# A change to a kernel

A Trainium2 kernel in Tile. Each change is traced through the code before it is run; then its result is given, and at the end why.

## The inputs

From the reference program:

~~~python
D_MODEL = 1024
BATCH = 1
SEQ = 256
DEPTH = 2
GRID_W = 64
CTX_LEN = 256
CHUNK = 64
N_MIXERS = 2
RET_HEADS = 4
RET_QK = D_MODEL
RET_V = 2 * D_MODEL
RET_DK = RET_QK // RET_HEADS
RET_DV = RET_V // RET_HEADS
RET_IN = 2 * RET_QK + 2 * RET_V
GLA_HEADS = 4
GLA_K = D_MODEL // 2
GLA_V = D_MODEL
GLA_DK = GLA_K // GLA_HEADS
GLA_DV = GLA_V // GLA_HEADS
GLA_GATE_RANK = 16
GLA_TAU = 16.0
GLA_IN = 2 * GLA_K + 2 * GLA_V + 2 * GLA_GATE_RANK
D_FF = ((8 * D_MODEL // 3 + 255) // 256) * 256
N_EXPERTS = 8
TOP_K = 2
D_FF_EXPERT = 7 * D_MODEL // 2
ROPE_BASE = 10000.0
EPS = 1e-6
N_RET = (DEPTH + 1) // 2
N_GLA = DEPTH // 2
kernel_name = 'hybrid_retention_gla_moe_prefix_dit'
_drawn_inputs = setup_inputs
def setup_inputs(seed: int = 0) -> dict:
    key = jax.random.key(seed)
    keys = iter(jax.random.split(key, 32))
    f32 = jnp.float32
    d = D_MODEL
    def nrm(shape, scale):
        return jax.random.normal(next(keys), shape, f32) * scale
    base_decay = jnp.log(-jnp.log1p(-(2.0 ** (-5.0 - jnp.arange(RET_HEADS, dtype=f32)))))
    return {
        'x': nrm((BATCH, SEQ, d), 1.0),
        'c': nrm((BATCH, d), 1.0),
        'ctx': nrm((BATCH, CTX_LEN, d), 1.0),
        'c_ctx': nrm((d,), 1.0),
        'ada_w': nrm((DEPTH, d, 6 * d), 0.5 * d ** -0.5),
        'ada_b': nrm((DEPTH, 6 * d), 0.02),
        'norm_mix_g': 1.0 + nrm((DEPTH, d), 0.02),
        'norm_ffn_g': 1.0 + nrm((DEPTH, d), 0.02),
        'final_g': 1.0 + nrm((d,), 0.02),
        'ret_w_in': nrm((N_RET, d, RET_IN), d ** -0.5),
        'ret_log_decay': base_decay[None, None, :] + nrm((N_RET, 2, RET_HEADS), 0.1),
        'ret_gn_w': 1.0 + nrm((N_RET, RET_V), 0.02),
        'ret_gn_b': nrm((N_RET, RET_V), 0.02),
        'ret_w_out': nrm((N_RET, RET_V, d), RET_V ** -0.5),
        'gla_w_in': nrm((N_GLA, d, GLA_IN), d ** -0.5),
        'gla_w_gate_up': nrm((N_GLA, 2, GLA_GATE_RANK, GLA_K), GLA_GATE_RANK ** -0.5),
        'gla_b_gate': nrm((N_GLA, 2, GLA_K), 0.1),
        'gla_norm_g': 1.0 + nrm((N_GLA, GLA_V), 0.02),
        'gla_w_out': nrm((N_GLA, GLA_V, d), GLA_V ** -0.5),
        'ffn_w_gate': nrm((N_RET, d, D_FF), d ** -0.5),
        'ffn_w_up': nrm((N_RET, d, D_FF), d ** -0.5),
        'ffn_w_down': nrm((N_RET, D_FF, d), D_FF ** -0.5),
        'moe_w_router': nrm((N_GLA, d, N_EXPERTS), d ** -0.5),
        'moe_w_gate': nrm((N_GLA, N_EXPERTS, d, D_FF_EXPERT), d ** -0.5),
        'moe_w_up': nrm((N_GLA, N_EXPERTS, d, D_FF_EXPERT), d ** -0.5),
        'moe_w_down': nrm((N_GLA, N_EXPERTS, D_FF_EXPERT, d), D_FF_EXPERT ** -0.5),
    }
def setup_inputs(seed=0):
    import zlib
    import numpy as np
    out = dict(_drawn_inputs(seed))
    spreads = {}
    factors = {'norm_mix_g': 3.826,
     'norm_ffn_g': 4.301,
     'final_g': 3.003,
     'ret_gn_w': 8.0,
     'ret_gn_b': 8.0,
     'gla_b_gate': 5.438,
     'gla_norm_g': 8.0}
    for name, (base, spread) in spreads.items():
        noise = np.random.default_rng([zlib.crc32(name.encode()), seed]).standard_normal(out[name].shape)
        drawn = base * np.exp(spread * noise) if base else spread * noise
        out[name] = jnp.asarray(drawn.astype(out[name].dtype))
    for name, factor in factors.items():
        out[name] = (out[name] * factor).astype(out[name].dtype)
    return out
~~~

## The kernel

This version passes the check below. Parts that the changes do not touch are left out, as marked.

~~~python
from contextlib import ExitStack
from itertools import chain
import concourse.bass as bass
import concourse.tile as tile
from concourse import mybir
from concourse._compat import with_exitstack
F32 = mybir.dt.float32
F32R = mybir.dt.float32r
AF = mybir.ActivationFunctionType
OP = mybir.AluOpType
P = 128
D = 1024
KT = D // P
NTOK = 512
DFF = 2816
EPS = 1e-6
BUFS = {"raw": 3, "wlo": 3, "whi": 4}
STREAMS = ((0, slice(256, 512)), (1, slice(0, 256)))
@with_exitstack
def tile_hybrid(ctx: ExitStack, tc: tile.TileContext, a, out):
    nc = tc.nc
    cp = ctx.enter_context(tc.tile_pool(name="cp", bufs=1))
    wp = ctx.enter_context(tc.tile_pool(name="wp", bufs=3))
    state = {"pieces": 2}
    def held(ends=None):
        order = ExitStack()
        for ins in ends or state.get("hold", ()):
            order.enter_context(tc.issue_after(ins))
        return order
    def slot(kind, dt=F32R):
        n = state[kind] = state.get(kind, 0) + 1
        pool, more = state.get("more", {}).get(kind, (None, 0))
        where = next(state["plan"][kind], None) if "plan" in state else None
# ... lines 34 to 40 left out
    def wraw(src):
        k = src.shape[1]
        v = slot("raw", F32)[:, :k * src.shape[2]].rearrange("p (k n) -> p k n", k=k)
        nc.sync.dma_start(v, src)
        return v
    def wsplit(src):
        if state.get("ready"):
            return state["ready"].pop(0)
        raw = wraw(src)
        k, n = src.shape[1:]
        hi, lo = (slot(kind)[:, :k * n].rearrange("p (k n) -> p k n", k=k) for kind in ("whi", "wlo"))
        with held():
            step = k // state["pieces"]
            for ks in (slice(i, i + step) for i in range(0, k, step)):
                nc.scalar.copy(hi[:, ks], raw[:, ks])
                nc.vector.tensor_sub(lo[:, ks], raw[:, ks], hi[:, ks].bitcast(F32))
# ... lines 57 to 60 left out
        nc.tensor.matmul(ps, lh, rh, start=first, stop=False)
        nc.tensor.matmul(ps, lh, rl, start=False, stop=False)
        nc.tensor.matmul(ps, ll, rh, start=False, stop=last)
    tp = ctx.enter_context(tc.tile_pool(name="tp", bufs=3))
    pro = ExitStack()
    pr = pro.enter_context(tc.tile_pool(name="pr", bufs=1, reuse_waits="tile"))
    tokens = [pr.tile([P, 2, D], F32, name=n) for n in ("tok_ctx", "tok_lat")]
    base = cp.tile([P, 131], F32, name="base")
    junk = pr.tile([P, D], F32, name="junk")
# ... lines 70 to 84 left out
    nc.scalar.dma_start(ld, a["ret_log_decay"][0].unsqueeze(0).to_broadcast([P, 2, 4]))
# ... lines 86 to 90 left out
    nc.vector.memset(inv, 1.0 / D)
# ... lines 92 to 97 left out
    hl = ap.tile([P, KT, NTOK], F32R, tag="hl", name="hl")
    vecT = cp.tile([P, 128], F32, name="vecT")
    wrt = cp.tile([P, KT, 8], F32, name="wrt")
# ... lines 101 to 103 left out
    mods = [cp.tile([P, 48, 2], F32, name=f"mod{i}") for i in range(2)]
    def new_ps(name="ps", bufs=None, tag="ps"):
        return state["pp"].tile([P, 512], F32, tag=tag, name=name, bufs=bufs or state["banks"])
    def gain(layer, which, base_col, A=None, ks=slice(0, KT)):
        A = A or cp.tile([P, KT, 2], F32, name=f"A{layer}{which}")
        n = ks.stop - ks.start
        g = vecT[:, base_col + ks.start:base_col + ks.stop].unsqueeze(2).to_broadcast([P, n, 2])
        sc = mods[layer][:, which * 24 + 8 + ks.start:which * 24 + 8 + ks.stop, :]
        nc.vector.scalar_tensor_tensor(A[:, ks, :], sc, 1.0, g, OP.add, OP.mult)
        return A
    def ada_raw(layer, c, hf):
        return wraw(rows(a["ada_w"][layer], hf * 512, 512, c * 512, 512))
    def ada_cols(layer, c0, n):
        ada_flush()
        ps = new_ps("psada")
        raw = wraw(rows(a["ada_w"][layer], 0, D, c0, n))
        for k in range(KT):
            g = 32 * (k % 4)
            nc.tensor.matmul(ps[g:g + 32, :n], cT[:, k, :], raw[:, k, :], start=k < 4, stop=k >= 4)
        ada_end(layer, c0, n, ps)
    def ada_chunk(layer, c):
        ada_flush()
        ps = new_ps("psada")
        for hf in range(2):
            raw = (state.get("ada_raw") or [ada_raw(layer, c, hf)]).pop(0)
            for k in range(4):
                nc.tensor.matmul(ps[32 * k:32 * k + 32, :], cT[:, hf * 4 + k, :], raw[:, k, :],
                                 start=hf == 0, stop=hf == 1)
        ada_end(layer, c * 512, 512, ps)
    def ada_end(layer, c0, n, ps):
        parts = []
        for i in range(0, n, 256):
            parts.append(tp.tile([P, 256], F32, tag="acc", name="part", bufs=2))
            nc.scalar.copy(parts[-1], ps[:, i:i + 256])
        def finish():
# ... lines 139 to 142 left out
            b = adabT[:, layer * 48 + r:layer * 48 + r + k].unsqueeze(2).to_broadcast([P, k, 2])
            nc.vector.tensor_tensor(mods[layer][:, r:r + k, :],
                                    ps2[:, 0:2 * k].rearrange("p (m s) -> p m s", s=2), b, OP.add)
        state["ada"] = finish
    def ada_flush():
        if state.get("ada"):
            state.pop("ada")()
    class Norm:
        def __init__(self, layer, which, A, stream):
            self.layer, self.which, self.A, (self.s, self.sl) = layer, which, A, stream
# ... lines 153 to 182 left out
        def spread(self):
# ... lines 184 to 186 left out
            nc.scalar.copy(self.r, ps)
        def apply(self, *kts):
            s, sl = self.s, self.sl
            A = self.A() if callable(self.A) else self.A
            for kt in kts:
                tmp = tp.tile([P, 256], F32, tag="half", name="tmp")
                B = mods[self.layer][:, self.which * 24 + kt, s:s + 1]
                nc.vector.scalar_tensor_tensor(tmp, xs[s][:, kt, :], A[:, kt, s:s + 1], self.r, OP.mult, OP.mult)
                nc.scalar.activation(hh[:, kt, sl], tmp, AF.Identity, bias=B)
                nc.vector.scalar_tensor_tensor(hl[:, kt, sl], tmp, B, hh[:, kt, sl].bitcast(F32), OP.add, OP.subtract)
# ... lines 197 to 202 left out
    class Boundary:
        def __init__(self, layer, which, base_col, order):
            A = []
            def get():
                if not A:
                    A.append(gain(layer, which, base_col))
                return A[0]
            self.order = order
            self.first, self.second = (Norm(layer, which, get, st) for st in order)
# ... lines 212 to 232 left out
    def add_gated(mt, ps, layer, which, streams, off=0):
        for s, sl in streams:
            g = mods[layer][:, which * 24 + 16 + mt, s:s + 1]
            nc.vector.scalar_tensor_tensor(xs[s][:, mt, :], ps[:, sl.start - off:sl.stop - off], g, xs[s][:, mt, :],
                                           OP.mult, OP.add)
    with ExitStack() as ph:
        p0 = ExitStack()
        state["pp"] = p0.enter_context(tc.tile_pool(name="pp", bufs=8, space=bass.MemoryType.PSUM))
        state["banks"] = 8
        ps = new_ps("psv")
# ... lines 243 to 246 left out
        for st, t in zip(STREAMS[::-1], tokens):
# ... lines 248 to 251 left out
            norms[-1].root(ss, 1.0 / D)
        for kt in range(KT):
# ... lines 254 to 257 left out
            nc.scalar.copy(xs[1][:, kt, :], ps[:, 0:256])
            nc.vector.tensor_copy(xs[0][:, kt, :], ps[:, 256:512])
        lat, cx = STREAMS
        def vectors():
            ps = new_ps("psv2")
            nc.tensor.transpose(ps[:, 128:224], adab, ident[:96, :96])
            nc.scalar.copy(adabT, ps[:, 128:224])
            nc.tensor.transpose(ps[:, 0:128], vec, ident)
            nc.scalar.copy(vecT, ps[:, 0:128])
        A = cp.tile([P, KT, 2], F32, name="A00")
        for n in norms:
            n.A = A
        def modulate(q):
            ada_flush()
            gain(0, 0, 16, A, slice(2 * q, 2 * q + 2))
# ... lines 273 to 282 left out
        retention(tc, nc, a, locals(), new_ps, wsplit, wraw, rows, mm3, add_gated, ada_chunk)
# ... lines 284 to 301 left out
def retention(tc, nc, a, env, new_ps, wsplit, wraw, rows, mm3, add_gated, ada_chunk):
    hh, hl, vecT, ident, cp, tp, epsc = (env[k] for k in ("hh", "hl", "vecT", "ident", "cp", "tp", "epsc"))
    w_in = a["ret_w_in"][0]
    w_out = a["ret_w_out"][0]
    with ExitStack() as ph:
# ... lines 307 to 329 left out
        def split(src, hi, lo):
            nc.scalar.copy(hi, src)
            nc.vector.tensor_sub(lo, src, hi.bitcast(F32))
        def pair(shape, tag):
            return [rp.tile([P] + shape, F32R, tag=tag + n, name=tag + n) for n in "hl"]
        def qk_proj(h):
            res = []
            for which, c0 in (("q", h * 256), ("k", 3072 + h * 256)):
                wh, wl = wsplit(rows(w_in, 0, D, c0, 256))
                th, tl = pair([2, NTOK], which)
                for dt in range(2):
                    ps = new_ps()
                    ms = slice(dt * 128, dt * 128 + 128)
                    for kt in range(KT):
                        mm3(ps, wh[:, kt, ms], wl[:, kt, ms], hh[:, kt, :], hl[:, kt, :], kt == 0, kt == KT - 1)
                    split(ps[:, 0:256], th[:, dt, 0:256], tl[:, dt, 0:256])
# ... lines 346 to 349 left out
                    cos, sin = (x.to_broadcast([P, 4, 64]) for x in (cos, sin))
                    nc.scalar.copy(sw[0:64], src[64:128])
                    nc.scalar.copy(sw[64:128], src[0:64])
# ... lines 353 to 355 left out
                    split(t, *(x[:, dt, 256:512].rearrange("p (r c) -> p r c", r=4) for x in (th, tl)))
                res.append((th, tl))
            return res
        def scores(q, k, dm, cm):
            pc, pl = pair([2, NTOK], "pc"), pair([2, 256], "pl")
# ... lines 361 to 374 left out
        def v_steps(h, v, n=2):
            pss = [new_ps() for _ in range(4)]
            step = KT // n
            for kt in range(KT):
# ... lines 379 to 381 left out
                for tt in range(4):
                    ts = slice(tt * 128, tt * 128 + 128)
                    mm3(pss[tt], hh[:, kt, ts], hl[:, kt, ts], wh[:, k, :], wl[:, k, :], kt == 0, kt == KT - 1)
# ... lines 385 to 387 left out
        def new_v():
            return pair([4, 512], "v")
# ... lines 390 to 420 left out
        def g_proj(h):
            g = [rp.tile([P, NTOK], F32, tag="g", name="g", bufs=4) for _ in range(4)]
            for hf in range(2):
                wh, wl = wsplit(rows(w_in, 0, D, 1024 + h * 512 + hf * 256, 256))
                for m in range(2):
                    ps = new_ps()
                    ms = slice(m * 128, m * 128 + 128)
                    for kt in range(KT):
                        mm3(ps, wh[:, kt, ms], wl[:, kt, ms], hh[:, kt, :], hl[:, kt, :], kt == 0, kt == KT - 1)
                    nc.scalar.activation(g[hf * 2 + m], ps, AF.Silu)
            return g
        def gated(h, o, g):
            oh, ol = [], []
            for ft in range(4):
# ... lines 435 to 446 left out
                nc.scalar.copy(oh[ft], u)
                nc.vector.tensor_sub(ol[ft], *(x.rearrange("p (t n) -> p t n", t=4) for x in (u, oh[ft].bitcast(F32))))
            return oh, ol
        def out_proj(h, oh, ol):
            ws = [wsplit(rows(w_out, h * 512 + hf * 256, 256, 0, D)) for hf in range(2)]
# ... lines 452 to 484 left out
        ada_chunk(0, 4)
        for h in range(4):
            if h < 3:
                g = g_proj(h)
                o = pv(pc, pl, v)
                ada_chunk(0, (5, 9, 7)[h])
# ... lines 491 to 494 left out
                ada_chunk(0, (8, 6, 10)[h])
# ... lines 496 to 498 left out
            else:
                o = pv(pc, pl, v)
                g = g_proj(h)
                ada_chunk(0, 11)
# ... lines 503 to 505 left out
def ffn(tc, nc, a, env, new_ps, wsplit, rows, mm3, add_gated):
    ada_chunk = env["ada_chunk"]
    hh, hl, tp = (env[k] for k in ("hh", "hl", "tp"))
    wg, wu, wd = (a["ffn_w_" + n][0] for n in ("gate", "up", "down"))
    with ExitStack() as ph:
        fp = ph.enter_context(tc.tile_pool(name="fp", bufs=2, reuse_waits="tile"))
        nc.sync.dma_start(env["wrt"], a["moe_w_router"][0].rearrange("(k p) e -> p k e", p=P))
        def up(c):
            gh, gl = wsplit(rows(wg, 0, D, c * 256, 256))
            uh, ul = wsplit(rows(wu, 0, D, c * 256, 256))
# ... lines 516 to 518 left out
            for part, cols in enumerate([slice(0, 256), slice(256, 512)] if c == 0 else [slice(0, 512)]):
                for m in range(2):
                    ms = slice(m * 128, m * 128 + 128)
                    pg, pu = banks[m]
                    for n, (ps, wh, wl) in enumerate(((pg, gh, gl), (pu, uh, ul))):
                        for kt in range(KT):
                            mm3(ps[:, cols], wh[:, kt, ms], wl[:, kt, ms], hh[:, kt, cols], hl[:, kt, cols],
# ... lines 526 to 531 left out
                    nc.scalar.copy(ah[:, m, cols], t)
                    nc.vector.tensor_sub(al[:, m, cols], t, ah[:, m, cols].bitcast(F32))
            return ah, al
        def down(cs, acts):
            ws = [wsplit(rows(wd, c * 256, 256, 0, D)) for c in cs]
# ... lines 537 to 553 left out
        for c in range(n):
# ... lines 555 to 557 left out
            if c < 10:
                ada_chunk(1, c)
# ... lines 560 to 563 left out
def gla(tc, nc, a, env, new_ps, wsplit, rows, mm3, add_gated):
    hh, hl, tp, vecT, ident, epsc = (env[k] for k in ("hh", "hl", "tp", "vecT", "ident", "epsc"))
# ... lines 566 to 568 left out
    with ExitStack() as ph:
# ... lines 570 to 578 left out
        rr = env["ap"].tile([P, KT, 256], F32, tag="x1", name="rr")
        v0 = gp.tile([P, 4, 512], F32, name="v0")
        slot = env["slot"]("raw", F32)
# ... lines 582 to 586 left out
        for d in range(2):
            for g in (0, 32, 64):
                nc.gpsimd.dma_start(wup[g + 16 * d:g + 16 * d + 16, d, :], a["gla_w_gate_up"][0, d])
            nc.gpsimd.dma_start(wup[96:98, d, :], a["gla_b_gate"][0, d:d + 1, :].to_broadcast([2, 512]))
# ... lines 591 to 607 left out
        def k_proj(ws, dst, cols, after=None):
            for p, (wh, wl) in enumerate(ws):
                ps = new_ps()
                for m in range(2):
                    ms = slice(m * 128, m * 128 + 128)
                    for kt in range(KT):
                        mm3(ps[:, m * 256:m * 256 + 256], wh[:, kt, ms], wl[:, kt, ms], hh[:, kt, cols],
                            hl[:, kt, cols], kt == 0, kt == KT - 1)
# ... lines 616 to 618 left out
                nc.scalar.copy(dst[:, 2 * p:2 * p + 2, :].rearrange("p h t -> p (h t)"), ps)
        def q_proj(p):
            wh, wl = wsplit(rows(w_in, 0, D, p * 256, 256))
            ps = new_ps()
            for m in range(2):
                ms = slice(m * 128, m * 128 + 128)
                for kt in range(KT):
                    mm3(ps[:, m * 256:m * 256 + 256], wh[:, kt, ms], wl[:, kt, ms], hh[:, kt, lat], hl[:, kt, lat],
# ... lines 627 to 646 left out
        def scores(p, res):
# ... lines 648 to 659 left out
            for lv, s in enumerate((128, 64, 32, 16, 8, 4, 2, 1)):
# ... lines 661 to 666 left out
                bm = B[:, :, :, 0, s - 1:s].to_broadcast([P, 2, n, s])
                cm = C[:, :, :, 1, 0:1].to_broadcast([P, 2, n, s])
# ... lines 669 to 682 left out
                if s == 128:
                    nc.scalar.copy(po.rearrange("p h j t -> p (h j t)"), ps)
                else:
                    nc.vector.copy_predicated(pd.rearrange("p h j t -> p (h j) t"),
                                              masks[:, lv - 1, :].unsqueeze(1).to_broadcast([P, 4, 128]),
# ... lines 688 to 693 left out
            for h in range(2):
# ... lines 695 to 700 left out
                nc.scalar.copy(pc[:, h, :, :].rearrange("p j t -> p (j t)"), ps)
            res.extend((pd, po, pc))
        def v_proj(p, res):
# ... lines 704 to 706 left out
            for hf in range(2):
                wh, wl = wsplit(rows(w_in, hf * 512, 512, 2048 + p * 512, 512))
                for k in range(4):
                    kt = hf * 4 + k
                    for tt in range(4):
                        ts = slice(tt * 128, tt * 128 + 128)
                        mm3(pss[tt], hh[:, kt, ts], hl[:, kt, ts], wh[:, k, :], wl[:, k, :], kt == 0, kt == KT - 1)
                    yield
            for tt in range(4):
                nc.scalar.copy(v[:, tt, :], pss[tt])
        def r_proj(p, res):
            r = rr[:, 4 * p:4 * p + 4, :]
            res.append(r)
            for hf in range(2):
                wh, wl = wsplit(rows(w_in, 0, D, 512 + p * 512 + hf * 256, 256))
                ps = new_ps()
                for m in range(2):
                    ms = slice(m * 128, m * 128 + 128)
                    for kt in range(KT):
                        mm3(ps[:, m * 256:m * 256 + 256], wh[:, kt, ms], wl[:, kt, ms], hh[:, kt, lat], hl[:, kt, lat],
                            kt == 0, kt == KT - 1)
                    yield
                nc.scalar.copy(r[:, 2 * hf:2 * hf + 2, :], ps.rearrange("p (m t) -> p m t", m=2))
        def pv(p, pd, po, pc, v):
            os = [t[:, 2 * p:2 * p + 2, :] for t in (q, kl)]
            ss = gc.tile([P, 4], F32, tag="ss", name="ss", bufs=2)
            for it in range(2):
# ... lines 734 to 741 left out
                for h in range(2):
                    nc.scalar.copy(os[it][:, h, :], ps[:, h * 256:h * 256 + 256])
# ... lines 744 to 747 left out
        def normed(os, ss):
# ... lines 749 to 756 left out
            nc.vector.tensor_tensor(u, u, r, OP.mult)
            nc.vector.tensor_scalar(u, u, -0.5, 1.5, OP.mult, OP.add)
            nc.vector.tensor_tensor(r, r, u, OP.mult)
            for it in range(2):
                nc.vector.tensor_tensor(os[it], os[it], r[:, 2 * it:2 * it + 2].unsqueeze(2).to_broadcast([P, 2, 256]), OP.mult)
            return os
        def gated(p, o, r):
            with tc.issue_after(last[0]):
                nc.scalar.activation(r, r, AF.Silu)
            oh, ol = (hh[:, 4 * p:4 * p + 4, i:i + 256] for i in (0, 256))
            for h in range(2):
                ps = new_ps()
                u = tp.tile([P, NTOK], F32, tag="sq", bufs=2, name="u")
                for m in range(2):
                    for it in range(2):
                        nc.tensor.transpose(ps[:, m * 256 + it * 128:m * 256 + it * 128 + 128],
                                            o[it][:, h, m * 128:m * 128 + 128], ident)
                    ft = 2 * h + m
                    i = 80 + 4 * p + ft
                    nc.vector.scalar_tensor_tensor(u[:, m * 256:m * 256 + 256], ps[:, m * 256:m * 256 + 256],
                                                   vecT[:, i:i + 1], r[:, ft, :], OP.mult, OP.mult)
                uv = u.rearrange("p (m t) -> p m t", m=2)
                nc.scalar.copy(oh[:, 2 * h:2 * h + 2, :], uv)
                nc.vector.tensor_sub(ol[:, 2 * h:2 * h + 2, :], uv, oh[:, 2 * h:2 * h + 2, :].bitcast(F32))
            return oh, ol
        def out_proj(p, oh, ol, then=None):
            ws = [wsplit(rows(w_out, p * 512 + hf * 256, 256, 0, D)) for hf in range(2)]
            if then:
                then(-1)
            for mt in range(KT):
                ps = new_ps()
                ms = slice(mt * 128, mt * 128 + 128)
                for ft in range(4):
                    wh, wl = ws[ft // 2]
                    mm3(ps[:, :256], wh[:, ft % 2, ms], wl[:, ft % 2, ms], oh[:, ft, :], ol[:, ft, :], ft == 0, ft == 3)
                add_gated(mt, ps, 1, 0, STREAMS[:1], off=256)
                if then:
                    then(mt)
                yield
        wk = [wsplit(rows(w_in, 0, D, 1536 + p * 256, 256)) for p in range(2)]
        run(k_proj(wk, kl, lat, env["edge2"].after))
        wa = env["wraw"](rows(w_in, 0, D, 3072, 32))
        wh = env["slot"]("whi")
        wh, wl = (wh[:, i:i + 768].rearrange("p (k c n) -> p k c n", k=KT, c=3) for i in (0, 768))
        wa = wa.unsqueeze(2).to_broadcast([P, KT, 3, 32])
        nc.scalar.copy(wh, wa)
        nc.vector.tensor_sub(wl, wa, wh.bitcast(F32))
        wh, wl = (t.rearrange("p k c n -> p k (c n)") for t in (wh, wl))
        wuh = gp.tile([98, 2, 512], F32R, name="wuh")
        aT = gp.tile([98, NTOK], F32R, name="aT")
        state = env["state"]
        state["hold"] = env["edge2"].second.ends
        with env["held"]():
            nc.scalar.copy(wuh, wup)
            nc.vector.scalar_tensor_tensor(wuh[64:98], wuh[64:98].bitcast(F32), env["base"][64:98, 130:131], wup[64:98],
                                           OP.mult, OP.add)
            for i in range(2):
                nc.scalar.copy(aT[96:98, i * 256:i * 256 + 256], one[96:98, :])
        def a_proj(cols):
            ps = new_ps()[0:96, 0:256]
            for kt in range(KT):
                mm3(ps, wh[:, kt, :], wl[:, kt, :], hh[:, kt, cols], hl[:, kt, cols], kt == 0, kt == KT - 1)
            nc.scalar.copy(aT[0:96, cols], ps)
            nc.vector.tensor_sub(aT[32:64, cols], ps[32:64, :], aT[32:64, cols].bitcast(F32))
        a_proj(lat)
        gates(lat, (257, 257))
        cumulate()
        run(q_proj(0))
        state.pop("hold")
        run(k_proj(wk, kc, slice(0, 256)))
        a_proj(slice(0, 256))
        gc = ph.enter_context(tc.tile_pool(name="gc", bufs=1, reuse_waits="tile"))
        v, r, s0, s1 = [], [], [], []
        def context_gates():
            gates(slice(0, 256), (0, 1))
            yield
        weave(chain(q_proj(1), context_gates(), v_proj(0, v), r_proj(0, r)), scores(0, s0), 15, 11)
        level = scores(1, s1)
        next(level)
        o = pv(0, *s0, v[0])
# ... lines 837 to 843 stand in the diff
    return tail
def moe(tc, nc, a, out, env, new_ps, wsplit, rows, mm3):
    hh, ap, tp, ident, mods = (env[k] for k in ("hh", "ap", "tp", "ident", "mods"))
    xT = env["xs"][0]
    wrt = env["wrt"]
    E, FE, FC = 8, 3584, 512
    NC = FE // FC
    lat = slice(256, 512)
    wg, wu, wd = (a["moe_w_" + n][0] for n in ("gate", "up", "down"))
    def sel(w, e):
        return w[e] if isinstance(e, int) else w[bass.ds(e, 1), :, :].rearrange("e k n -> (e k) n")
    with ExitStack() as ph:
        mp = ph.enter_context(tc.tile_pool(name="mp", bufs=1, reuse_waits="tile"))
# ... lines 857 to 869 stand in the diff
        w3 = mp.tile([P, 4, 2], F32, name="w3")
        def rstd(parts):
            m, t, r, u = (w3[:, i, :] for i in range(4))
            if len(parts) > 1:
                nc.vector.tensor_tensor(m, *parts, OP.add)
            nc.vector.tensor_scalar(m, m if len(parts) > 1 else parts[0], 1.0 / D, EPS, OP.mult, OP.add)
            nc.scalar.activation(t, m, AF.Sqrt)
            nc.vector.reciprocal(r, t)
            nc.vector.tensor_tensor(u, m, r, OP.mult)
            nc.vector.tensor_tensor(u, u, r, OP.mult)
            nc.vector.tensor_scalar(u, u, -0.5, 1.5, OP.mult, OP.add)
            nc.vector.tensor_tensor(r, r, u, OP.mult)
            return r
        def spread_row(col, dst):
            ps = new_ps()
            for k in range(4):
                nc.tensor.matmul(ps[:, k * 128:k * 128 + 128], col(k).to_broadcast([P, P]), ident, start=True, stop=True)
            nc.scalar.copy(dst, ps if len(dst.shape) == 2 else ps.rearrange("p (a n) -> p a n", a=dst.shape[1]))
        us = [new_ps() for _ in range(2)]
        ss = mp.tile([P, 2, 2], F32, name="ss")
        def route(kt):
            for tt in range(2):
                nc.tensor.matmul(us[tt][:, 0:E], xT[:, kt, tt * 128:tt * 128 + 128], aw[:, kt, :],
                                 start=kt == 0, stop=kt == KT - 1)
        def turn_tokens(q):
            for tt in range(2):
                ps = new_ps()
                for k in range(4):
                    nc.tensor.transpose(ps[:, k * 128:k * 128 + 128],
                                        xT[:, q * 4 + k, tt * 128:tt * 128 + 128], ident)
                junk = tp.tile([P, NTOK], F32, tag="sq", bufs=2, name="junk")
# ... lines 901 to 928 stand in the diff
        r = rstd([ss[:, 0, :], ss[:, 1, :]])
# ... lines 930 to 937 stand in the diff
                t = tp.tile([P, NTOK], F32, tag="sq", bufs=2, name="t")
                tv, xv, hv, lv = (v.rearrange("p (a n) -> p a n", a=2)
                                  for v in (t, xl[:, tt, qs], th[:, tt, qs], tl[:, tt, qs]))
                nc.vector.scalar_tensor_tensor(tv, xv, r[:, tt:tt + 1], A_b[q].rearrange("p (a n) -> p a n", a=2), OP.mult, OP.mult)
                nc.vector.tensor_tensor(tv, tv, B_b[q].rearrange("p (a n) -> p a n", a=2), OP.add)
                i = nc.scalar.copy(hv, tv)
                state["hold"] = [i.ins, nc.vector.tensor_sub(lv, tv, hv.bitcast(F32)).ins]
        gt = mp.tile([P, 2, E, E], F32, name="gt")
        eq = mp.tile([P, 2, E, E], F32, name="eq")
        selm = mp.tile([P, 2, E], F32, name="selm")
        gate = mp.tile([P, 2, E], F32, name="gate")
        mx = mp.tile([P, 2], F32, name="mx")
        other = lg.unsqueeze(2).to_broadcast([P, 2, E, E])
        mine = lg.unsqueeze(3).to_broadcast([P, 2, E, E])
        nc.vector.tensor_tensor(gt, other, mine, OP.is_gt)
        nc.vector.tensor_tensor(eq, other, mine, OP.is_equal)
        nc.vector.tensor_tensor(eq, eq, tri.unsqueeze(1).to_broadcast([P, 2, E, E]), OP.mult)
        nc.vector.tensor_tensor(gt, gt, eq, OP.add)
        nc.vector.tensor_reduce(selm, gt, mybir.AxisListType.X, OP.add)
        nc.vector.tensor_scalar(selm, selm, 1.5, None, OP.is_lt)
        pos = mp.tile([P, 2, E], F32, name="pos")
        ps = new_ps()
        nc.tensor.matmul(ps[:, 0:8], upper, selm[:, 0, :], start=True, stop=True)
        nc.tensor.matmul(ps[:, 8:16], one, selm[:, 0, :], start=True, stop=False)
        nc.tensor.matmul(ps[:, 8:16], upper, selm[:, 1, :], start=False, stop=True)
        pv = pos.rearrange("p t e -> p (t e)")
        nc.vector.scalar_tensor_tensor(pv, ps[:, 0:16], 1.0, selm.rearrange("p t e -> p (t e)"), OP.add, OP.mult)
        nc.vector.tensor_scalar(pv, pv, -1.0, None, OP.add)
        hidden(0)
        cmax = mp.tile([1, 1], F32, name="cmax")
        cint = mp.tile([1, 1], mybir.dt.int32, name="cint")
        def late():
            env["ada_flush"]()
            ps = new_ps()
            nc.tensor.matmul(ps[:, 0:8], one, selm[:, 0, :], start=True, stop=False)
            nc.tensor.matmul(ps[:, 0:8], one, selm[:, 1, :], start=False, stop=True)
            nc.vector.tensor_reduce(cmax, ps[0:1, 0:8], mybir.AxisListType.X, OP.max)
            nc.vector.tensor_copy(cint, cmax)
            nc.vector.tensor_reduce(mx, lg, mybir.AxisListType.X, OP.max)
            nc.vector.tensor_tensor(gate, lg, mx.unsqueeze(2).to_broadcast([P, 2, E]), OP.subtract)
            nc.scalar.activation(gate, gate, AF.Exp)
            nc.vector.tensor_tensor(gate, gate, selm, OP.mult)
            nc.vector.tensor_reduce(mx, gate, mybir.AxisListType.X, OP.add)
            nc.vector.reciprocal(mx, mx)
            nc.vector.tensor_tensor(gate, gate, mx.unsqueeze(2).to_broadcast([P, 2, E]), OP.mult)
            for hf in range(2):
                spread_row(lambda k: mods[1][:, 40 + 4 * hf + k, 0:1], g2b[:, hf * 512:hf * 512 + 512])
        env["p0"].close()
        env["state"]["pp"] = ph.enter_context(tc.tile_pool(name="pm", bufs=8, space=bass.MemoryType.PSUM, reuse_waits="tile"))
        env["state"]["banks"] = 6
        xs = [hh]
# ... lines 989 to 995 stand in the diff
            GT = GG[:, 4 * odd + 2:4 * odd + 2 + n, :].rearrange("p e (t s) -> p e t s", t=2)
            gs = xp.tile([P, n], F32, tag="gs", name="gs")
            xh, xw = (xs[1 - odd][:, :, i:i + w].rearrange("p k (e s) -> p k e s", e=n) for i in (0, 256))
            def onehot():
                for tt in range(2):
                    for e in range(n):
                        nc.vector.tensor_scalar(G[:, tt, e, :], iota, p_col(tt, e), None, OP.is_equal)
            def turned():
                ps = new_ps()
                for e in range(n):
                    for tt in range(2):
                        nc.tensor.matmul(ps[:, e:e + 1], G[:, tt, e, :].bitcast(F32), g_col(tt, e),
                                         start=tt == 0, stop=tt == 1)
                nc.vector.tensor_copy(gs, ps[:, 0:n])
                ps = new_ps()
                for e in range(n):
                    for tt in range(2):
                        c = (e * 2 + tt) * 128
                        nc.tensor.transpose(ps[:, c:c + 128], G[:, tt, e, :].bitcast(F32), ident)
                nc.scalar.copy(GT, ps[:, 0:n * 256].rearrange("p (e t s) -> p e t s", e=n, t=2))
            def piece(kt):
                ps = new_ps()
                ks = slice(kt * 128, kt * 128 + 128)
                for o, src in ((0, th), (w, tl)):
                    for tt in range(2):
                        nc.tensor.matmul(ps[:, o:o + w], src[:, tt, ks], G[:, tt].rearrange("p e s -> p (e s)"),
                                         start=tt == 0, stop=tt == 1)
                nc.scalar.copy(xh[:, kt].rearrange("p e s -> p (e s)"), ps[:, 0:w])
                eng(xw[:, kt].rearrange("p e s -> p (e s)"), ps[:, w:2 * w])
            pieces = [onehot] + [lambda kt=kt: piece(kt) for kt in range(KT)] + [turned]
            return pieces, [(xh[:, :, e, :], xw[:, :, e, :], gs[:, e:e + 1], GT[:, e]) for e in range(n)]
        def part(w, k, n):
            return w[:, k, n * 512:n * 512 + 512]
        def up(e, c, xh, xw, mid=()):
            pss = []
            for w in (wg, wu):
                ps = new_ps()
                for hf in range(2):
                    wh, wl = wsplit(rows(sel(w, e), hf * 512, 512, c * FC, FC))
                    for k in range(4):
                        kt = hf * 4 + k
                        mm3(ps, xh[:, kt, :], xw[:, kt, :], wh[:, k, :], part(wl, k, 0), kt == 0, kt == KT - 1)
                    if mid and w is wg and hf == 0:
                        mid[0]()
                pss.append(ps)
                t = tp.tile([P, NTOK], F32, tag="sq", bufs=2, name="t") if w is wg else t
                if w is wg:
                    nc.scalar.activation(t, ps, AF.Silu)
                else:
                    nc.vector.tensor_tensor(t, t, ps, OP.mult)
            return t
        def turn(t):
            ps = new_ps()
            for k in range(4):
                nc.tensor.transpose(ps[:, k * 128:k * 128 + 128], t[:, k * 128:k * 128 + 128], ident)
            ah = xp.tile([P, 4, P], F32R, tag="ah", name="ah")
            al = xp.tile([P, 4, P], F32R, tag="al", name="al")
            pv = ps.rearrange("p (k s) -> p k s", k=4)
            nc.scalar.copy(ah, pv)
            nc.vector.tensor_sub(al, pv, ah.bitcast(F32))
            return ah, al
        def down(e, c, ah, al, y):
            for hf in range(2):
                wh, wl = wsplit(rows(sel(wd, e), c * FC + hf * 256, 256, 0, D))
                for k in range(2):
                    ft = hf * 2 + k
                    for nh in range(2):
                        ns = slice(nh * 512, nh * 512 + 512)
                        mm3(y[nh], ah[:, ft, :], al[:, ft, :], wh[:, k, ns], part(wl, k, nh),
                            c == 0 and ft == 0, c == NC - 1 and ft == 3)
        def scale(y, gs):
            yh, yl = (yy[:, 4 * i:4 * i + 4, :] for i in range(2))
            for nh in range(2):
                ns, rs = slice(nh * 512, nh * 512 + 512), slice(2 * nh, 2 * nh + 2)
                t = tp.tile([P, NTOK], F32, tag="sq", bufs=2, name="t")
                nc.vector.scalar_tensor_tensor(t, y[nh], gs, g2b[:, ns], OP.mult, OP.mult)
                t = t.rearrange("p (a n) -> p a n", a=2)
                nc.scalar.copy(yh[:, rs, :], t)
                nc.vector.tensor_sub(yl[:, rs, :], t, yh[:, rs, :].bitcast(F32))
            return yh, yl
        def scatter(GT, ys, tt, nh):
# ... lines 1077 to 1080 left out
            nc.vector.tensor_tensor(xl[:, tt, ns], xl[:, tt, ns], ps, OP.add)
# ... lines 1082 to 1088 left out
        def gathered(e):
            pieces, res = gather(lambda tt, i: pos[:, tt, e + i:e + i + 1], lambda tt, i: gate[:, tt, e + i:e + i + 1], 2,
                                 nc.scalar.copy)
# ... lines 1092 to 1098 left out
        yy = ap.tile([P, KT, 256], F32R, tag="x1", name="yy")
# ... lines 1100 to 1103 left out
        items = [(e, c) for e in range(E) for c in range(NC)]
        prev, y = None, None
        for e, c in items:
# ... lines 1107 to 1109 left out
            if e % 2 == 1 and c == 1 and e + 1 < E:
                todo += gathered(e + 1)
            if prev is None:
                t = up(e, c, ex[e][0], ex[e][1], [rest])
                state.pop("hold")
# ... lines 1115 to 1126 left out
        down(E - 1, NC - 1, *turn(prev[2]), y)
        for p in todo + scattered(E - 1, y):
            p()
        env["state"].pop("more")
        many = nc.values_load(cint[0:1, 0:1], min_val=0, max_val=256)
        with tc.If(many > 128):
            nc.vector.tensor_scalar(pos, pos, -128.0, None, OP.add)
            with tc.For_i(0, E, 1) as e:
# ... lines 1135 to 1144 left out
                for t in (pos, gate):
                    r = mp.tile([P, 2, E], F32, tag="rot", name="rot")
                    nc.vector.tensor_copy(r[:, :, 0:E - 1], t[:, :, 1:E])
                    nc.vector.tensor_copy(r[:, :, E - 1:E], t[:, :, 0:1])
                    nc.vector.tensor_copy(t, r)
        slot = env["slot"]
        fg = slot("raw", F32)[:, :D]
        nc.scalar.dma_start(fg, a["final_g"].unsqueeze(0).to_broadcast([P, D]))
        for tt in range(2):
            sq = slot("raw", F32)[:, :D]
            nc.scalar.activation(sq, xl[:, tt, :], AF.Square, accum_out=ss[:, 0, tt:tt + 1])
        r = rstd([ss[:, 0, :]])
        for tt in range(2):
            o = slot("raw", F32)[:, :D]
            nc.vector.scalar_tensor_tensor(o, xl[:, tt, :], r[:, tt:tt + 1], fg, OP.mult, OP.mult)
# ... lines 1160 to 1179 left out
    for at, t in ((0, np.arange(4)), (4, np.arange(64))):
# ... lines 1181 to 1214 left out
~~~

## The check

Each version is built for the chip and then run in the instruction-level simulator with its race detector on. The run must end, and the outputs must be finite and agree with the reference within bounds. A version can fail by a data race, a semaphore race, a deadlock, NaN or inf, wrong values, a read of memory that it has not written, or a refusal by the build. The simulator fills memory that was never written with NaN and refuses most reads of bytes that still belong to an earlier tile. Tile gives a tile its slot at its first write; tiles of one tag take their slots in the order in which the code first writes them, while other ready work may be reordered; a deadlock over slots is found when the kernel is built.

## Change 1, to the kernel above

~~~diff
--- before.py
+++ after.py
@@ -837,7 +837,12 @@
         weave(chain(v_proj(1, v), r_proj(1, r)), level, 12, 8)
         g = [gated(0, normed(*o), r[0])]
         o = pv(1, *s1, v[1])
+        spare = env["ap"].tile([P, 2, 2048], F32, tag="hl", name="spare")
+        state["spare"] = [lambda i=i: spare[:, i, :] for i in range(2)]
+        state["plan"] = {"raw": iter(state["spare"]), "wlo": iter([]), "whi": iter([])}
+        state["ada_raw"] = [env["ada_raw"](1, 10, hf) for hf in range(2)]
         run(out_proj(0, *g[0]))
+        env["ada_chunk"](1, 10)
         g.append(gated(1, normed(*o), r[1]))
     def tail(then):
         run(out_proj(1, *g[1], then=then))
@@ -857,13 +862,13 @@
         xp = ph.enter_context(tc.tile_pool(name="xp", bufs=2))
         env["state"]["more"] = {"raw": (mp, 3), "wlo": (mp, 0), "whi": (mp, 0)}
         km = mp.tile([P, 320], F32, name="km")
+        xl = mp.tile([P, 2, D], F32, name="xl")
+        g2b = mp.tile([P, D], F32, name="g2b")
+        state = env["state"]
         nc.gpsimd.dma_start(km, a["k_moe"])
         upper, iota, tri = km[:, 0:128], km[:, 128:256], km[:, 256:320].rearrange("p (e f) -> p e f", e=E)
         one = mp.tile([P, P], F32, name="one")
         nc.vector.memset(one, 1.0)
-        xl = mp.tile([P, 2, D], F32, name="xl")
-        th = mp.tile([P, 2, D], F32R, name="th")
-        tl = mp.tile([P, 2, D], F32R, name="tl")
         A = env["gain"](1, 1, 40, mp.tile([P, KT, 2], F32, name="A11"))
         aw = mp.tile([P, KT, E], F32, name="aw")
         nc.vector.tensor_tensor(aw, wrt, A[:, :, 0:1].to_broadcast([P, KT, E]), OP.mult)
@@ -901,28 +906,29 @@
                 nc.scalar.activation(junk, ps, AF.Square, accum_out=ss[:, q, tt:tt + 1])
                 nc.vector.tensor_copy(xl[:, tt, q * 512:q * 512 + 512], ps)
         state = env["state"]
-        g2b = mp.tile([P, D], F32, name="g2b")
         A_b = [g2b[:, 512 * q:512 * q + 512] for q in range(2)]
         B_b = [xp.tile([P, 512], F32, tag="ah", name="ab") for _ in range(2)]
         cb = mp.tile([P, E], F32, name="cb")
         def then(mt):
             if mt < 0:
-                spare = ap.tile([P, 2, 2048], F32, tag="hl", name="spare")
-                state["plan"] = {"raw": iter(["a", "a", lambda: spare[:, 0, :], lambda: spare[:, 1, :], lambda: ap.tile([P, 2048], F32, tag="x1", name="xr"), "b", "b", "b"]), "wlo": iter([]), "whi": iter([])}
+                spare = state["spare"]
+                state["plan"]["raw"] = iter(["b", "b", "a", "a", "a", "a", "a", lambda: ap.tile([P, 2048], F32, tag="x1", name="xr"), "b", *spare, "b", "b"])
+                state["ada_raw"] = [env["ada_raw"](1, 11, hf) for hf in range(2)]
+                env["ada_chunk"](1, 11)
                 state["ready"] = [wsplit(rows(sel(wg, 0), hf * 512, 512, 0, FC)) for hf in range(2)]
-                state["ada_raw"] = [env["ada_raw"](1, c, hf) for c in (10, 11) for hf in range(2)]
-                ps = new_ps()
-                for kt in range(KT):
-                    nc.tensor.matmul(ps[:, 0:E], mods[1][:, 24 + kt, 0:1].to_broadcast([P, P]), wrt[:, kt, :],
-                                     start=kt == 0, stop=kt == KT - 1)
-                nc.scalar.copy(cb, ps[:, 0:E])
-                for q in range(2):
-                    spread_row(lambda k: A[:, 4 * q + k, 0:1], A_b[q])
-                    spread_row(lambda k: mods[1][:, 24 + 4 * q + k, 0:1], B_b[q])
             if mt == 5:
                 turn_tokens(0)
+        def rows_of_h():
+            for q in range(2):
+                spread_row(lambda k: A[:, 4 * q + k, 0:1], A_b[q])
+                spread_row(lambda k: mods[1][:, 24 + 4 * q + k, 0:1], B_b[q])
         state["pieces"] = 1
         env["tail"](then)
+        ps = new_ps()
+        for kt in range(KT):
+            nc.tensor.matmul(ps[:, 0:E], mods[1][:, 24 + kt, 0:1].to_broadcast([P, P]), wrt[:, kt, :],
+                             start=kt == 0, stop=kt == KT - 1)
+        nc.scalar.copy(cb, ps[:, 0:E])
         turn_tokens(1)
         for kt in range(KT):
             route(kt)
@@ -930,8 +936,9 @@
         lg = mp.tile([P, 2, E], F32, name="lg")
         for tt in range(2):
             nc.vector.scalar_tensor_tensor(lg[:, tt, :], us[tt][:, 0:E], r[:, tt:tt + 1], cb, OP.mult, OP.add)
-        env["ada_chunk"](1, 10)
-        env["ada_chunk"](1, 11)
+        rows_of_h()
+        th = mp.tile([P, 2, D], F32R, name="th")
+        tl = mp.tile([P, 2, D], F32R, name="tl")
         def hidden(q):
             qs = slice(512 * q, 512 * q + 512)
             for tt in range(2):
@@ -989,7 +996,7 @@
         GG = ap.tile([P, KT, 256], F32R, tag="x0", name="GG")
         def gather(p_col, g_col, n, eng=nc.scalar.copy):
             w = n * 128
-            odd = state["pair"] = 1 - state.get("pair", 1)
+            odd = state["pair"] = 1 - state.get("pair", 0)
             if not odd and len(xs) < 2:
                 xs.append(ap.tile([P, KT, NTOK], F32R, tag="hl", name="xb"))
             G = GG[:, 4 * odd:4 * odd + 2, 0:w].rearrange("p t (e s) -> p t e s", e=n)
~~~

### Trace

1. The diff, hunk by hunk.
   - gla: `spare` [P, 2, 2048] F32, tag "hl", is taken at the end of gla; `state["spare"]`, `state["plan"]` and two early raws for ada chunk (1,10) are set, and `ada_chunk(1, 10)` follows out_proj(0).
   - moe head: `xl`, `g2b` and `state` are named earlier; `th` and `tl` leave this place.
   - `then`: a raw plan of 13 entries, chunk 11 run here, row spreads and `cb` taken out.
   - After the tail: the `cb` matmuls. After `lg`: `rows_of_h()`, then `th`, `tl`. The two old ada_chunk calls go.
   - gather: the first parity changes from 0 to 1.

2. Size and lifetime of `spare`. `hl` is [P, 8, 512] at 4 bytes, 16384 B per partition; `spare` is 2*2048*4 = 16384 B. Does anyone still need the old `hl`? Its last gla readers are the mm3 calls in v_proj(1) and r_proj(1), both run to the end by `weave(...)` above the new lines. out_proj(0) and out_proj(1) read `oh, ol`, which are slices of `hh`. The DMAs into `spare` therefore come after the last read in code order, and the slot passes with Tile's release wait. No later line of gla or of the tail reads `hl`.

3. Early raws. Each `ada_raw(1, 10, hf)` has k=4, n=512, so 2048 floats: `spare[:, 0, :]` for hf=0 and `spare[:, 1, :]` for hf=1. `ada_chunk` pops them in that order, matching `cT[:, hf * 4 + k, :]`. When the list is empty it is falsy, but two pops for two halves leave no third use. The plan iterator is then exhausted, and `next(..., None)` gives None, as the empty "wlo" and "whi" iterators already do in the passing version. The slot body is left out.

4. Pending finish closures and the "acc" tag. `ada_end` takes 2 parts with bufs=2 and leaves a finish pending. Can a third "acc" tile be asked for before the finish, giving a slot cycle? After chunk 10 come `normed`, `gated(1)`, the tail's wsplit pair and `then(-1)`. gated uses "sq"; the tile names of normed are partly left out. `ada_chunk(1, 11)` begins with `ada_flush()`, so chunk 10's parts are read before chunk 11's parts are written. Chunk 11's finish stays pending through turn_tokens ("sq"), route and hidden ("sq"), and `late` flushes it. No printed user of "acc" lies between.

5. Values of `mods`. Chunk 10 covers columns 5120..5631, blocks 40..43; chunk 11 covers 44..47. `late` reads `mods[1][:, 40 + 4 * hf + k]` after its own `env["ada_flush"]()`. Moe's gain reads 32..39, and B reads 24..31, which are chunks 6 to 9 and were needed at the same place or earlier before. `g2b` first holds `A_b`, now written after `lg`; `hidden` reads it later, and `late` overwrites it. Against `late`, the placing of hidden(1) does not change.

6. `cb`. It was written in `then(-1)` and is now written after `env["tail"](then)` and before `lg` reads it. Its matmuls use `wrt` and blocks 24..31, with start on kt=0 and stop on kt=7 into their own bank. `us` tiles take slots only at route, so the two banks they hold come after it. `rows_of_h` takes four banks one by one, each evacuated by a scalar copy. `B_b` uses two "ah" slots of xp, bufs=2, the same count as before; the first `turn` asks for "ah" after hidden.

7. `th`, `tl`, `xl`, `g2b`. `th` and `tl` are named before `def hidden`, whose first call is later still, and gather reads them only after. turn_tokens(0) at mt=5 writes `xl`, which is named before. Every name keeps its shape and pool, so the total in mp is unchanged and no space sum is needed.

8. The 13-entry plan. Trips: ada 11 takes b, b; the two ready wsplits take a, a. Item (0,0): wg comes from ready, wu takes a, a. Item (0,1), four up loads: a, x1, b, spare0. Then down of chunk 0: spare1, b; the last b goes to the next load. For an x1 use, is `rr` finished? gated(1) read it within gla, earlier in code. Does `yy` collide? It is named before the loop, but its first write is in `scale`, after down of chunk 6 of expert 0; `xr` is written and read in item 1. By the slot-at-first-write rule the order is xr, then yy.

9. Reuse of `spare` against `xb`. gather: first call odd = 1 - 0 = 1, so xs[0] = `hh` and GG[:, 4:8]. Second call odd = 0, `xb` appended with tag "hl", xs[1] = xb and GG[:, 0:4]. The printed trigger is `e % 2 == 1 and c == 1`, so the second call is at item (1,1), index 8. spare1's last use is near item 1 or 2. So every access to `spare` comes before xb's first write. Were xb taken at the first gather, as under the old parity, the late spare entries would clash; the parity change is what removes that.

10. First gather into `hh`. Its last earlier readers are the out_proj(1) matmuls in the tail. The pieces write `hh[:, kt, 0:256]` and `[256:512]` for all kt; same tile, so Tile orders the write after the reads. Third call (item (3,1)): odd=1, writes `hh` while experts 2 and 3 read `xb`; experts 0 and 1 are done. Fourth call: xb, with 4 and 5 on `hh`. The pair alternation holds.

11. Fallback under `tc.If`. Four calls leave pair = 0, so the fifth is odd=1: `hh` and GG[:, 4:7] with n=1, w=128. `xb` already exists, so no allocation is missing. The last pair's scattered work reads xb's side and is emitted before. In the For_i body, whose lines are partly left out, one traced gather writes and reads the same buffer per trip.

12. wlo pressure. The tail's ws pair plus ready need four lo tiles with three bufs; the fourth waits for out_proj(1) to finish. out_proj(1) depends on nothing behind that wait: chunk 11 uses raws, "acc" and PSUM banks, but no lo tile. No cycle appears.

13. Weighing. The riskiest new access is the second use of `spare` in the expert loop against `xb` on the same slot; `if not odd and len(xs) < 2` with the first parity of 1 closes it. What remains open is the left-out slot body and any hidden "acc" user in normed. The forecast is that the version passes.

Verdict before the run: it passes the check (chance of passing: 80 in 100).

### Result

The version passed the check.

## Why change 1 passed

A near version deadlocked:

~~~text
DeadlockException: Deadlock detected!
Tile raw2_8940 (needed by I-8941, InstDMACopy from kernel.py::44) is waiting for a slot of tag 'raw2' (without tag= or offset=, a tile's tag is its name) of pool 'mp' (bufs=3); all of that tag's slots are held by raw2_8809, raw2_8894, raw2_8913.
Tile xb_8622 (needed by I-8633, InstTensorCopy from kernel.py::1030) is waiting for a slot of tag 'hl' of pool 'ap' (bufs=1); all of that tag's slots are held by spare_8131.
[cut]
~~~

From that version to this one:

~~~diff
--- before.py
+++ after.py
@@ -997,5 +997,5 @@
         def gather(p_col, g_col, n, eng=nc.scalar.copy):
             w = n * 128
-            odd = state["pair"] = 1 - state.get("pair", 1)
+            odd = state["pair"] = 1 - state.get("pair", 0)
             if not odd and len(xs) < 2:
                 xs.append(ap.tile([P, KT, NTOK], F32R, tag="hl", name="xb"))
~~~

The risky point is tag `hl` of pool `ap`, which has one slot. `spare` takes it at the end of `gla`. `then` keeps `*spare` as entries 10 and 11 of the 13-entry raw plan, and these fall to loads of the first expert items. `xb` needs the same slot, so its first write waits until those loads have been made and read, and they must not in turn depend on `xb`.

With `state.get("pair", 0)` the first gather gets `odd` = 1. It fills `xs[0]`, which is `hh`, and skips `xs.append(...)`. The second gather, queued at item (1,1), index 8, appends `xb`, after both `spare` entries are spent.

The near version had `state.get("pair", 1)`, so the first gather got `odd` = 0 and asked for `xb` before those loads. Its message shows the clash: `xb_8622` waits for `hl`, held by `spare_8131`, while `raw2_8940` waits for a `raw2` slot. The held `raw2` tiles are likely waiting on matmuls that need `xb`, and `spare` is likely held for the same reason; the cut message does not show that link.

The slot rule is the check's statement, and the pair of tiles comes from the message. That deadlock came from the build, so nothing reached a chip.

The trace in hindsight. The forecast was right. Step 9 decided it: it placed the second gather at item (1,1), index 8, and said that `xb` at the first gather would clash with the late `spare` entries, as the near version shows. Step 3 rested on the left-out body of `slot`, step 4 on hidden lines of `normed`, and steps 8, 9 and 11 on left-out loop lines. The pass settles the doubts of step 13 about slots: no cycle over `hl` or `acc` arises in this build. It does not show whether step 11's `tc.If` branch ran.

To carry over. When a one-slot tag is lent to a temporary tile whose uses run into a later loop, list the temporary's last use and the next tile's first write in code order, working out any parity or toggle that decides which call makes that first write.
